# A change to a kernel

A Trainium2 kernel in raw Bass. Each change is traced through the code before it is run; then its result is given, and at the end why.

## The inputs

From the reference program:

~~~python
D_MODEL = 1024
BATCH = 1
SEQ = 1024
DEPTH = 2
QBLOCK = 128
WINDOW = 128
EPS = 1e-6
ROPE_THETA = 10000.0
MLA_HEADS = D_MODEL // 128
MLA_Q_RANK = D_MODEL // 4
MLA_KV_RANK = D_MODEL // 8
MLA_NOPE = 64
MLA_ROPE = 32
MLA_V = 64
SWA_HEADS = D_MODEL // 128
SWA_KV_HEADS = SWA_HEADS // 4
SWA_HEAD_DIM = 64
FOX_HEADS = D_MODEL // 64
FOX_HEAD_DIM = 64
FOX_WIDTH = FOX_HEADS * FOX_HEAD_DIM
FORGET_BIAS_INIT = 2.0
EVEN_WIDTH = MLA_HEADS * MLA_V + SWA_HEADS * SWA_HEAD_DIM
EVEN_SPLITS = (MLA_Q_RANK, MLA_KV_RANK, MLA_ROPE, SWA_HEADS * SWA_HEAD_DIM,
               SWA_KV_HEADS * SWA_HEAD_DIM, SWA_KV_HEADS * SWA_HEAD_DIM, EVEN_WIDTH)
ODD_SPLITS = (FOX_WIDTH, FOX_WIDTH, FOX_WIDTH, FOX_HEADS, FOX_WIDTH)
N_EVEN = (DEPTH + 1) // 2
N_ODD = DEPTH // 2
DEPTH_2 = 1
MIX_WIDTH = D_MODEL
MLSTM_WIDTH = D_MODEL // 2
MLSTM_HEADS = 4
MLSTM_HEAD_DIM = MLSTM_WIDTH // MLSTM_HEADS
CHUNK = 64
CONV_WIDTH = 4
POOL_WIDTH = MIX_WIDTH - MLSTM_WIDTH
MEM_LEN = 256
def setup_inputs(seed=0):
    out = dict(first_inputs(seed))
    for name, value in second_inputs(seed + 1).items():
        if name != "x":
            out[name + "_2"] = value
    return out
def setup_inputs(seed=0):
    import zlib
    import numpy as np
    out = dict(_drawn_inputs(seed))
    spreads = {}
    factors = {'e_g_in': 3.056,
     'e_g_q_a': 8.0,
     'e_g_kv_a': 8.0,
     'e_sinks': 36.514,
     'b_i_2': 64.0,
     'head_norm_g_2': 4.912,
     'router_bias_2': 2.912,
     'ln_moe_b_2': 2.853,
     'o_g_in': 8.0,
     'o_b_f': 5.364,
     'pool_scale_2': 3.677}
    for name, (base, spread) in spreads.items():
        noise = np.random.default_rng([zlib.crc32(name.encode()), seed]).standard_normal(out[name].shape)
        drawn = base * np.exp(spread * noise) if base else spread * noise
        out[name] = __import__('jax').numpy.asarray(drawn.astype(out[name].dtype))
    for name, factor in factors.items():
        out[name] = (out[name] * factor).astype(out[name].dtype)
    return out
~~~

## The kernel

This version passes the check below. Parts that the changes do not touch are left out, as marked.

~~~python
from contextlib import ExitStack
import concourse.bass as bass
from concourse import mybir
F32 = mybir.dt.float32
BF16 = mybir.dt.bfloat16
I32 = mybir.dt.int32
U32 = mybir.dt.uint32
ALU = mybir.AluOpType
ACT = mybir.ActivationFunctionType
AXX = mybir.AxisListType.X
MUL, ADD, SUB, MAX, MIN = ALU.mult, ALU.add, ALU.subtract, ALU.max, ALU.min
S = 1024
# ... lines 13 to 42 left out
KW = 256
class Event:
    def __init__(self, sem, base=0):
        self.sem, self.base, self.n = sem, base, 0
    def block(self, n):
        at = self.n
        self.n += n
        return at
    def again(self, n=0):
        at = self.block(n)
        return Event(self.sem, self.base + at)
# ... lines 54 to 60 left out
    def wait_ge(self, event, value):
        if value > self.seen.get(id(event), 0):
            self.eng.wait_ge(event.sem, event.base + value)
            self.seen[id(event)] = value
# ... lines 65 to 72 left out
def program(nc, x, positions, e_g_in, e_w_in, e_g_q_a, e_w_q_up, e_g_kv_a, e_w_kv_up, e_sinks, e_w_out,
# ... lines 74 to 78 left out
    with ctx:
# ... lines 80 to 83 left out
        PS = ctx.enter_context(nc.psum_tensor("banks", [128, 4096], F32))
# ... lines 85 to 103 left out
        HT = area(32 * KW).rearrange("p (k s) -> p k s", k=8)
# ... lines 105 to 107 left out
        XB = [area(4 * KW) for _ in range(3)]
# ... lines 109 to 115 left out
        def bank(b, n=1):
            return PS[:, 512 * b:512 * (b + n)]
        def cols(buf, t):
            return buf[:, :, 128 * t:128 * t + 128]
        def tiled(buf, k):
            return buf.rearrange("p (k c) -> p k c", k=k)
# ... lines 122 to 127 left out
        def mm(o, a, b, start, stop):
            return pe.matmul(o, a, b, start=start, stop=stop)
# ... lines 130 to 146 left out
        w_g2 = tiled(weights("gates of swa", 2, 1), 8)
# ... lines 148 to 163 left out
        P = Waits(pe)
# ... lines 165 to 294 left out
        def pe_entry():
            P.wait_ge(d_c, 16)
            for i in range(NT + 2):
# ... lines 298 to 304 left out
                if 1 <= i <= NT:
# ... lines 306 to 311 left out
                    for k in range(NK):
                        m = mm(bank(6 + t % 2)[:, 0:416], HT[:, k, 128 * t:128 * t + 128], wA[:, k, :], k == 0, k == 7)
# ... lines 314 to 327 left out
        def act_entry():
            act_entry_squares(0)
            act_entry_squares(1)
            for i in range(NT + 2):
# ... lines 332 to 339 left out
                if i < NT:
                    C.wait_ge(x_turned, 2 * i + 1)
                    act.activation(HT[:, 0:4, 128 * i:128 * i + 128], tiled(bank(4), 4), ACT.Copy).then_inc(ht_a.sem, 1)
# ... lines 343 to 352 left out
        def dve_entry():
# ... lines 354 to 358 left out
            for i in range(NT + 3):
# ... lines 360 to 369 left out
                if i < NT:
                    V.wait_ge(x_turned, 2 * i + 2)
                    vec.tensor_copy(HT[:, 4:8, 128 * i:128 * i + 128], tiled(bank(5), 4)).then_inc(ht_v.sem, 1)
# ... lines 373 to 482 left out
        at8 = [stats(8) for _ in range(6)]
# ... lines 484 to 585 left out
        def dve_pairs(st, largest, gate, gate_ready, filler):
            for s in range(st.n + 2):
                if s < st.n:
                    largest(s)
                if 1 <= s <= st.n:
                    i = s - 1
                    p, t, a8 = i // 8, i % 8, at8[i % 6]
                    V.wait_ge(ex_done, st.ex + 2 * i + 2)
                    vs(vec.reciprocal(a8[:, 4:6], a8[:, 2:4]))
# ... lines 595 to 598 left out
                    vec.tensor_tensor(tiled(st.GR[:, i % 4, :], 2), tiled(gate(p, t), 2),
                                      a8[:, 4:6].rearrange("p (h c) -> p h c", c=1).to_broadcast([128, 2, 64]),
# ... lines 601 to 617 left out
        def act_gate(src, u, free):
            C.wait_ge(gate_done, free)
            act.activation(GE[u % 2][:, 0:128], src, ACT.Tanh, scale=0.5).then_inc(f_a.sem, 1)
        def dve_gate(dst, src, u, f):
            V.wait_ge(f_a, f)
            vec.scalar_tensor_tensor(dst, GE[u % 2][:, 0:128], 1.0, src, ADD, MUL).then_inc(gate_done.sem, 1)
        GT = [tiled(XB[0], 8), tiled(XB[1], 8)]
# ... lines 625 to 637 left out
        def pe_mla_unit(q, u):
# ... lines 639 to 641 left out
            else:
                landed(P, "gates of mla")
                for k in range(NK):
                    m = mm(mla_bank(q, u)[:, 0:128], HT[:, k, 128 * n:128 * n + 128], w_g1[:, k, 128 * q:128 * q + 128],
# ... lines 646 to 663 left out
        def act_mla_unit(q, u):
# ... lines 665 to 672 left out
            else:
                act_gate(zb[:, 0:128], 8 * q + n, mla.g + 8 * q + n - 1)
        def act_mla_filler(s):
            if s < 24:
                for u in MLA_STEPS[s % 8]:
                    act_mla_unit(s // 8 + 1, u)
        def dve_mla_unit(q, u):
            kind, n = MLA_UNITS[u]
            if kind == "g":
                dve_gate(GT[q % 2][:, n, :], mla_bank(q, u)[:, 0:128], 8 * q + n, mla.fa + 10 * q + u + 1)
        def dve_mla_filler(s):
            if s < 24:
                for u in MLA_STEPS[s % 8]:
                    dve_mla_unit(s // 8 + 1, u)
        def pe_mla_scores(s):
            p, t = s // 8, s % 8
            n = 128 * (t + 1)
            P.wait_ge(f_a, mla.fa + 10 * p + 5)
            for h in range(2):
                P.wait_ge(ex_done, mla.ex + 2 * s - 1 + h)
                sc = bank(2 * h, 2)
                for b in range(0, n, 512):
                    w = min(512, n - b)
                    mm(sc[:, b:b + w], QT8[0:96, 2 * p + h, 128 * t:128 * t + 128], KA[2 * (p % 2) + h][0:96, b:b + w], True,
                       b + w != n)
                mm(sc[:, n - 128:n], identb[:, :], maskq[:, :], False, True).then_inc(s_done.sem, 1)
        def pe_mla():
            for u in range(4, 10):
                pe_mla_first(u)
            meet(P, queries_over)
            P.wait_ge(f_a, mla.fa + 9)
            P.wait_ge(gate_done, mla.g + 7)
            pe_pairs(mla, pe_mla_scores, lambda p, h, b: VM[:, b, 64 * (2 * p + h):64 * (2 * p + h) + 64], pe_mla_filler)
        def act_mla_exponentials(s):
            n, a8 = 128 * (s % 8 + 1), at8[s % 6]
            for h in range(2):
                C.wait_ge(mx_done, mla.mx + 2 * s + h + 1)
                if 2 * s + h >= 3:
                    i, h_ = divmod(2 * s + h - 3, 2)
                    mla.turned(C, ("p", i, h_, i % 8 // 4))
                act.activation(mla.weights(s, h)[:, 0:n], bank(2 * h, 2)[:, 0:n], ACT.Exp, bias=a8[:, h:h + 1],
                               accum_out=a8[:, 2 + h:3 + h]).then_inc(ex_done.sem, 1)
        def act_mla():
            meet(C, queries_over)
            for u in range(10):
                act_mla_unit(0, u)
            act_pairs(mla, act_mla_exponentials, act_mla_filler)
        def dve_mla_largest(s):
            n, a8 = 128 * (s % 8 + 1), at8[s % 6]
            for h in range(2):
                V.wait_ge(s_done, mla.s + 2 * s + h + 1)
                vec.tensor_reduce(a8[:, h:h + 1], bank(2 * h, 2)[:, 0:n], AXX, MAX, negate=True).then_inc(mx_done.sem, 1)
        def dve_mla():
            meet(V, queries_over)
            for u in range(10):
                dve_mla_unit(0, u)
            dve_pairs(mla, dve_mla_largest, lambda p, t: GT[p % 2][:, t, :], lambda p, t: mla.g + 8 * p + t + 1, dve_mla_filler)
        KS = [scr(0, 1024), scr(4, 1024)]
        VS = tiled(scr(8, 1024), 8)
        QS = [scr(12, 1024), scr(16, 1024)]
        SW = [scr(20 + 2 * i, 512) for i in range(4)]
        PW = [scr(28 + 2 * i, 512) for i in range(8)]
        GRS = [tiled(scr(44, 512), 4), tiled(XB[2][:, 512:1024], 4)]
        GRTS = scr(46, 512)
        DM = CST[:, C_DM:C_DM + 256]
        sw_added, sw_max, sw_exp = event("window_masked"), event("window_max"), event("window_exponentials")
        sw_turned, sw_out, sw_pv, sw_gated = event("window_turned"), event("window_turned_out"), event("window_values"), event("window_gated")
        ws_done, sw_gr = event("window_scores"), event("window_gates_by_sums")
        for e in (sw_added, sw_max, sw_exp, ws_done, sw_gr):
            e.block(32)
        for e in (sw_pv, sw_gated):
            e.block(8)
        sw_turned.block(40)
        sw_out.block(40)
        swa_f, swa_fa, swa_g = f_pe.block(50), f_a.block(50), gate_done.block(32)
        swa_over = over(sw_gated, sw_out, f_a, gate_done, sw_turned, sw_pv)
        SWA_FIRST = [("k", 0, 0), ("k", 0, 1)] + [("v", 0, t) for t in range(8)] + [("q", 0, 0), ("q", 0, 1)]
        SWA_STEPS = [[("g", s // 8, s % 8)] + ([("q", s // 8 + 1, s % 8 // 5)] if s < 24 and s % 8 in (2, 5) else []) for s in range(32)]
        SWA_UNITS = SWA_FIRST + [u for step in SWA_STEPS for u in step]
        def swa_gates(n):
# ... lines 753 to 758 stand in the diff
            kind, q, j = unit
            if kind == "k":
                for k in range(NK):
                    m = mm(bank(b), w_skv[:, k, 0:128], HT[:, k, 512 * j:512 * j + 512], k == 0, k == 7)
            elif kind == "v":
                for k in range(NK):
                    m = mm(bank(b)[:, 0:128], HT[:, k, 128 * j:128 * j + 128], w_skv[:, k, 128:256], k == 0, k == 7)
            elif kind == "q":
                landed(P, "queries of swa")
                for k in range(NK):
                    m = mm(bank(b), w_sq[:, k, 128 * q:128 * q + 128], HT[:, k, 512 * j:512 * j + 512], k == 0, k == 7)
            else:
                landed(P, "gates of swa")
                for k in range(NK):
                    m = mm(bank(b)[:, 0:128], HT[:, k, 128 * j:128 * j + 128], w_g2[:, k, 128 * q:128 * q + 128], k == 0, k == 7)
            m.then_inc(f_pe.sem, 1)
        def act_swa_unit(unit, b):
            kind, q, j = unit
            C.wait_ge(f_pe, swa_f + SWA_UNITS.index(unit) + 1)
            if kind == "k":
                for g in range(2):
                    for h in range(2):
                        m = act.activation(KS[g][64 * h:64 * h + 64, 512 * j:512 * j + 512],
                                           bank(b)[64 * g:64 * g + 64, :], ACT.Copy)
                m.then_inc(f_a.sem, 1)
            elif kind == "v":
                act.activation(VS[:, j, :], bank(b)[:, 0:128], ACT.Copy, scale=0.5).then_inc(f_a.sem, 1)
            elif kind == "q":
                C.wait_ge(ws_done, 8 * (q - 1))
                act.activation(QS[q % 2][:, 512 * j:512 * j + 512], bank(b), ACT.Copy, scale=0.125).then_inc(f_a.sem, 1)
            else:
                act_gate(bank(b)[:, 0:128], 8 * q + j, swa_g + 8 * q + j - 1)
        def dve_swa_unit(unit, b):
            kind, q, j = unit
            if kind == "g":
                V.wait_ge(sw_gr, 8 * (q - 1))
                dve_gate(GT[q % 2][:, j, :], bank(b)[:, 0:128], 8 * q + j, swa_fa + SWA_UNITS.index(unit) + 1)
        swa_turn = {}
        for s in range(32 + 3):
            if 1 <= s <= 32:
                swa_turn["p", s - 1] = len(swa_turn)
            if s >= 6 and s % 4 == 2:
                swa_turn["o", s // 4 - 1] = len(swa_turn)
        def swa_steps(s):
            return SWA_STEPS[s] if s < 32 else []
        def pe_swa():
            meet(P, mla_over)
            landed(P, "keys of swa")
            for n, unit in enumerate(SWA_FIRST):
                pe_swa_unit(unit, 6 + n % 2, n - 1)
            for s in range(32 + 3):
                if s < 32:
# ... lines 811 to 818 stand in the diff
                               KS[p // 2][64 * h:64 * h + 64, k0:k0 + 256 - lo], True, True)
                    m.then_inc(ws_done.sem, 1)
                if s >= 5 and s % 4 == 1:
                    g = s // 4 - 1
                    p = g // 2
                    P.wait_ge(sw_out, swa_turn["p", s - 2] + 1)
                    P.wait_ge(sw_gated, g)
                    for i in range(4 * g, 4 * g + 4):
                        t = i % 8
                        blocks = [1] if t == 0 else [0, 1]
                        for c in blocks:
                            for h in range(2):
                                m = mm(bank(6)[64 * h:64 * h + 64, 128 * (i % 4):128 * (i % 4) + 128],
                                       VS[:, t - 1 + c, 64 * (p // 2):64 * (p // 2) + 64],
# ... lines 833 to 839 stand in the diff
                    tb, sw3 = bank(4 + k % 2), tiled(SW[i % 4], 2)
                    P.wait_ge(sw_exp, i + 1)
                    P.wait_ge(sw_out, k - 1)
                    for h in range(2):
                        for c in ([1] if i % 8 == 0 else [0, 1]):
# ... lines 845 to 851 stand in the diff
                    P.wait_ge(sw_gr, 4 * g + 4)
                    P.wait_ge(sw_out, k - 1)
                    for m_ in range(4):
                        m = tr(bank(4 + k % 2)[:, 128 * m_:128 * m_ + 128], GRS[g % 2][:, m_, :])
                    m.then_inc(sw_turned.sem, 1)
        def act_swa():
            meet(C, mla_over)
            for n, unit in enumerate(SWA_FIRST):
                act_swa_unit(unit, 6 + n % 2)
            for s in range(32 + 3):
                if s < 32:
                    lo = 128 if s % 8 == 0 else 0
                    sw3, a8 = tiled(SW[s % 4], 2), at8[s % 6]
                    C.wait_ge(sw_max, s + 1)
                    for h in range(2):
                        act.activation(sw3[:, h, lo:256], sw3[:, h, lo:256], ACT.Exp, bias=a8[:, h:h + 1],
# ... lines 868 to 874 stand in the diff
                    k = swa_turn["p", i]
                    C.wait_ge(sw_turned, k + 1)
                    C.wait_ge(sw_pv, i // 4 - 1)
# ... lines 878 to 884 stand in the diff
                    C.wait_ge(sw_turned, k + 1)
                    C.wait_ge(sw_gated, g)
                    act.activation(GRTS, bank(4 + k % 2), ACT.Copy).then_inc(sw_out.sem, 1)
        def dve_swa():
            meet(V, mla_over)
            for s in range(32 + 4):
# ... lines 891 to 897 stand in the diff
                    for h in range(2):
                        m = vec.scalar_tensor_tensor(sw3[:, h, lo:256], DM[:, lo:256], -2.0 ** -(2 * p + h + 1),
                                                     sc[:, 512 * h + lo:512 * h + 256], MUL, ADD)
                    m.then_inc(sw_added.sem, 1)
                    V.wait_ge(sw_added, s + 1)
                    vs(vec.tensor_reduce(a8[:, 0:2], sw3[:, :, lo:256], AXX, MAX))
                    vs.done()
                    vs(vec.tensor_tensor(a8[:, 0:2], a8[:, 0:2], snk[:, 2 * p:2 * p + 2], MAX))
                    vs.done()
                    vs(vec.tensor_tensor(a8[:, 2:4], snk[:, 2 * p:2 * p + 2], a8[:, 0:2], SUB))
                    vec.tensor_scalar(a8[:, 0:2], a8[:, 0:2], -1.0, None, MUL).then_inc(sw_max.sem, 1)
                if 1 <= s <= 32:
                    a8 = at8[(s - 1) % 6]
                    V.wait_ge(sw_exp, s)
                    vs(vec.tensor_tensor(a8[:, 4:6], a8[:, 4:6], a8[:, 2:4], ADD))
                    vs.done()
                    vs(vec.reciprocal(a8[:, 6:8], a8[:, 4:6]))
                if 2 <= s <= 33:
                    i = s - 2
                    p, t, a8 = i // 8, i % 8, at8[i % 6]
                    V.wait_ge(gate_done, swa_g + i + 1)
                    if i >= 8:
                        V.wait_ge(sw_turned, swa_turn["o", i // 4 - 2] + 1)
                    vs.done()
                    vec.tensor_tensor(tiled(GRS[i // 4 % 2][:, i % 4, :], 2), tiled(GT[p % 2][:, t, :], 2),
                                      a8[:, 6:8].rearrange("p (h c) -> p h c", c=1).to_broadcast([128, 2, 64]),
                                      MUL).then_inc(sw_gr.sem, 1)
                if s >= 7 and s % 4 == 3:
                    g = s // 4 - 1
                    V.wait_ge(sw_pv, g + 1)
                    V.wait_ge(sw_out, swa_turn["o", g] + 1)
# ... lines 929 to 935 stand in the diff
            load_k(w_skv, wi[:, 928:1184], d_w[1])
            load_k(w_g2, wi[:, 1696:2208], d_w[2])
            Y.wait_ge(pv_done, mla.pv + 8)
            load_k(w_sq, wi[:, 416:928], d_w[0])
            load_k(w_o1[0], e_w_out[0][:, 0:512], d_w[3])
            Y.wait_ge(f_pe, swa_f + swa_queries(3))
            load_k(w_o1[1], e_w_out[0][:, 512:1024], d_w[0])
        class Step:
            def __init__(self, sq):
                self.eps, self.pow, self.xn = eps_done.block(NT), pow_done.block(NT), xn_done.block(NT)
                self.sq = sq_done.block(NT) if sq else None
                self.turn, self.a, self.v = x_turned.block(2 * NT), ht_a.block(NT), ht_v.block(NT)
                self.proj, self.res = proj_done.block(NT), res_done.block(NT)
        def load_tile(src, t, st):
            d = d_x[t % 3]
            load(XB[t % 3], src[128 * t:128 * t + 128, :], d)
        def x_landed(eng, base, t):
            eng.wait_ge(d_x[t % 3], base[t % 3] + 16 * (t // 3 + 1))
        def x_block():
            return [d.block(16 * n) for d, n in zip(d_x, (3, 3, 2))]
        x_entry = x_block()
        def pe_out(st, w, names, before, more=None, ahead=None):
            meet(P, before)
            for n in names:
                landed(P, n)
            for i in range(NT + 2):
                if i < NT:
                    sb = bank(2 * (i % 2), 2)
                    P.wait_ge(res_done, st.res + i - 1)
                    for n in range(2):
                        for k in range(NK):
                            m = mm(sb[:, 512 * n:512 * n + 512], OT[:, k, 128 * i:128 * i + 128], w[n][:, k, :], k == 0, k == 7)
                    m.then_inc(proj_done.sem, 1)
                elif i == NT and ahead is not None:
                    ahead()
                if 1 <= i <= NT:
                    P.wait_ge(xn_done, st.xn + i)
                    P.wait_ge(ht_a, st.a + i - 1)
                    P.wait_ge(ht_v, st.v + i - 1)
                    turn_tile(XN[(i - 1) % 2], x_turned)
                if i >= 2 and more is not None:
                    P.wait_ge(ht_a, st.a + i - 1)
                    P.wait_ge(ht_v, st.v + i - 1)
                    more(i - 2)
        def act_turned(st, t):
            C.wait_ge(x_turned, st.turn + 2 * t + 1)
            act.activation(HT[:, 0:4, 128 * t:128 * t + 128], tiled(bank(4), 4), ACT.Copy).then_inc(ht_a.sem, 1)
        def dve_turned(st, t):
            V.wait_ge(x_turned, st.turn + 2 * t + 2)
            vec.tensor_copy(HT[:, 4:8, 128 * t:128 * t + 128], tiled(bank(5), 4)).then_inc(ht_v.sem, 1)
        def act_out_rms(st, before, stored):
            meet(C, before)
            for i in range(NT + 1):
                if i < NT:
                    C.wait_ge(res_done, st.res + i + 1)
                    C.wait_ge(x_turned, st.turn + 2 * i - 2)
                    if stored is not None and i >= 2:
                        C.wait_ge(d_sn[i % 2], stored[i % 2] + 16 * (i // 2))
                    act.activation(XN[i % 2], XB[i % 3], ACT.Square, scale=1.0 / 32.0,
                                   accum_out=ent[i % 3][:, 0:1]).then_inc(sq_done.sem, 1)
                if i >= 1:
                    act_turned(st, i - 1)
        def dve_out_rms(st, before, xb, gains):
            meet(V, before)
            for i in range(NT + 1):
                if i < NT:
                    s, buf = ent[i % 3], XB[i % 3]
                    V.wait_ge(proj_done, st.proj + i + 1)
                    x_landed(V, xb, i)
                    vec.tensor_tensor(buf, buf, bank(2 * (i % 2), 2), ADD).then_inc(res_done.sem, 1)
                if i >= 1:
                    dve_turned(st, i - 1)
                if i < NT:
                    V.wait_ge(sq_done, st.sq + i + 1)
                    vec.tensor_scalar(s[:, 1:2], s[:, 0:1], EPS, None, ADD).then_inc(eps_done.sem, 1)
                    V.wait_ge(d_g, gains)
                    V.wait_ge(pow_done, st.pow + i + 1)
                    vec.scalar_tensor_tensor(XN[i % 2], buf, s[:, 2:3], GN_O, MUL, MUL).then_inc(xn_done.sem, 1)
        def pool_rms(st):
            for i in range(NT):
# ... lines 1016 to 1058 left out
        def load_fox(p):
            wo_ = o_w_in[0]
            for j, at in enumerate((0, 1024, 2048, 3088)):
                load_k(fw[p][:, :, 128 * j:128 * j + 128], wo_[:, at + 128 * p:at + 128 * p + 128], d_w[(1, 3)[p % 2]])
# ... lines 1063 to 1090 left out
        def pe_forget(n):
            for k in range(NK):
                m = mm(bank(6 + n)[0:16, :], WF[:, k, 0:16], HT[:, k, 512 * n:512 * n + 512], k == 0, k == 7)
# ... lines 1094 to 1099 left out
        def pe_fox_unit(q, j):
            landed(P, f"fox {q}")
            zb = fox_bank(q, j)
            if j < 4:
                w, n = j // 2, j % 2
                for k in range(NK):
                    m = mm(zb, fw[q][:, k, 128 * w:128 * w + 128], HT[:, k, 512 * n:512 * n + 512], k == 0, k == 7)
            else:
                for half in range(2):
                    t = 2 * (j - 4) + half
                    for k in range(NK):
                        m = mm(zb[:, 256 * half:256 * half + 256], HT[:, k, 128 * t:128 * t + 128], fw[q][:, k, 256:512],
# ... lines 1112 to 1165 left out
        def act_fox_exponentials(s):
            n, a8 = 128 * (s % 8 + 1), at8[s % 6]
            for h in range(2):
                C.wait_ge(mx_done, fox.mx + 2 * s + h + 1)
                w = fox.weights(s, h)[:, 0:n]
                act.activation(w, w, ACT.Exp, bias=a8[:, h:h + 1], scale=-1.0, accum_out=a8[:, 2 + h:3 + h]).then_inc(ex_done.sem, 1)
# ... lines 1172 to 1182 left out
        def dve_fox_largest(s):
            p, n, a8 = s // 8, 128 * (s % 8 + 1), at8[s % 6]
            V.wait_ge(d_aug[p % 2], 32 * (p // 2 + 1))
            for h in range(2):
# ... lines 1187 to 1189 left out
                vec.tensor_tensor_reduce(fox.weights(s, h)[:, 0:n], NB[p % 2][:, h, 0:n], bank(2 * h, 2)[:, 0:n], 1.0, BIG,
                                         ADD, MIN, a8[:, h:h + 1]).then_inc(mx_done.sem, 1)
# ... lines 1192 to 1232 left out
        class Units:
# ... lines 1234 to 1241 left out
            def bank(self, key):
                return bank(6 + self.of[key][0] % 2)
            def free(self, key):
# ... lines 1245 to 1313 left out
        def load_mix(h):
            for j in range(4):
                at = 512 * j + 128 * h
                load_k(mw[h][:, :, 128 * j:128 * j + 128], w_in_2[0][:, at:at + 128], d_w[turns[h]])
# ... lines 1318 to 1345 left out
        def pe_mix_qk(h, w, n):
            landed(P, f"mix {h}")
            zb = mix.free(("qk"[w], h, n))
            for k in range(NK):
                m = mm(zb, mw[h][:, k, 128 * w:128 * w + 128], HT[:, k, 512 * n:512 * n + 512], k == 0, k == 7)
            m.then_inc(f_pe.sem, 1)
        def pe_mix_vo(h, t):
            zb = mix.free(("vo", h, t))
            for k in range(NK):
                m = mm(zb[:, 0:256], HT[:, k, 128 * t:128 * t + 128], mw[h][:, k, 256:512], k == 0, k == 7)
            m.then_inc(f_pe.sem, 1)
        def pe_mix_wb(h):
            P.wait_ge(gate_step, 7)
            for n in range(2):
                mm(mix.free(("wb", h, n)), SEL[0:4, 128 * h:128 * h + 128], T1[0:4, 512 * n:512 * n + 512], True,
# ... lines 1361 to 1452 left out
        def pe_mix_gates(n):
            gb = mix.free(("ig", n))
            for k in range(NK):
                m = mm(gb[0:36, :], WF[:, k, :], HT[:, k, 512 * n:512 * n + 512], k == 0, k == 7)
# ... lines 1457 to 1462 left out
        def pe_mix_gates_2():
# ... lines 1464 to 1469 left out
            mm(mix.free("so")[:, 0:32], ones_r[:, 0:128], SO4[0:4, :], True, True).then_inc(f_pe.sem, 1)
# ... lines 1471 to 1704 left out
        def pe_pools(s):
            for piece in POOLS.get(s, ()):
                g = piece[1]
                if piece[0] == "u":
                    n = piece[2]
                    landed(P, "pools")
                    ub = mix.free(piece)
                    for k in range(NK):
                        m = mm(ub, w_pin[:, k, 128 * g:128 * g + 128], HT[:, k, 512 * n:512 * n + 512], k == 0, k == 7)
                    m.then_inc(f_pe.sem, 1)
                else:
                    landed(P, "pool mix")
                    P.wait_ge(pool_in, 4 - g)
                    for n in range(2):
                        mm(mix.free(("pm", g, n)), w_pmix[:, g, :], UM[g % 2][:, 512 * n:512 * n + 512], True,
# ... lines 1720 to 1767 left out
        def dve_out_ln(st, before, xb, gains, stored, per=16):
# ... lines 1769 to 1791 left out
        def act_out_ln(st, before, ahead=None):
# ... lines 1793 to 1864 left out
        def pe_cross_keys(j, c):
            landed(P, f"memory {j}")
            kb = xu.free(("k", j, c))
# ... lines 1868 to 1880 left out
        def pe_cross():
# ... lines 1882 to 1886 left out
            for j in range(2):
                landed(P, f"memory {2 + j}")
                for t in range(2):
                    vb = xu.free(("v", j, t))
# ... lines 1891 to 1893 left out
            for j in range(2):
                landed(P, f"cross {j}")
                for c in range(4):
                    for n in range(2):
                        qb = xu.free(("q", j, c, n))
                        for k in range(NK):
                            m = mm(qb, wq[j][:, k, 128 * c:128 * c + 128], HT[:, k, 512 * n:512 * n + 512], k == 0, k == 7)
# ... lines 1901 to 1903 left out
            for s in range(NT + 3):
                if s < NT:
                    P.wait_ge(xe_done, s - 1)
                    sc = bank(2 * (s % 2), 2)
                    for h in range(4):
                        for k in range(2):
                            m = mm(sc[:, 256 * h:256 * h + 256], OT[:, 2 * h + k, 128 * s:128 * s + 128], KX[:, 2 * h + k, :],
# ... lines 1911 to 1946 left out
        def act_cross():
# ... lines 1948 to 1958 left out
            for s in range(NT + 3):
# ... lines 1960 to 1964 left out
                if s < NT:
                    C.wait_ge(xm_done, s + 1)
                    C.wait_ge(px_turned, 2 * s - 2)
                    sc, e = bank(2 * (s % 2), 2), ent8[s % 3]
                    for h in range(4):
                        m = act.activation(PX[s % 2][:, 256 * h:256 * h + 256], sc[:, 256 * h:256 * h + 256], ACT.Exp,
# ... lines 1971 to 2051 left out
        def pe_route(t):
            P.wait_ge(d_r, 48)
            for k in range(NK):
                m = mm(bank(6)[:, 16 * t:16 * t + 16], HT[:, k, 128 * t:128 * t + 128], RW[:, k, :], k == 0, k == 7)
# ... lines 2056 to 2432 left out
        def pe_all():
            for e in range(16):
                wb, wd = tiled(WR[e % 2], 8), tiled(WD[e % 2], 2)
                P.wait_ge(fb_w[e % 2], 48 * (e // 2 + 1))
                for t in range(NT):
# ... lines 2438 to 2442 left out
                    for k in range(NK):
                        m = mm(bank(6 + i % 2), HT[:, k, 128 * t:128 * t + 128], wb[:, k, :], k == 0, k == 7)
# ... lines 2445 to 2655 left out
~~~

## The check

Each version is built for the chip and then run in the instruction-level simulator with its race detector on. The run must end, and the outputs must be finite and agree with the reference within bounds. A version can fail by a data race, a semaphore race, a deadlock, NaN or inf, wrong values, a read of memory that it has not written, or a refusal by the build. The simulator fills memory that was never written with NaN and refuses most reads of bytes that still belong to an earlier tile. The race detector takes semaphore waits and drains, with what follows from them, as order. Queue order serves between TensorE's matmuls and transposes, except in the row-tile case below; on another engine it does not order a compute instruction's write after an earlier compute instruction's read, whatever the distance. It also counts as data races, when nothing orders them, two engines on one PSUM bank and 32-partition quadrant, reads included; two matmuls from different row tiles of one tiling mode into one bank and quadrant; and two Pool instructions in which different Q7 cores both read or both write the same 16 partitions, the cores being counted from each operand's start partition. A wait on an engine's compute instruction covers its earlier compute instructions. Most reads of SBUF or PSUM bytes last written under another tensor's name are refused, padding included.

## Change 1, to the kernel above

~~~diff
--- before.py
+++ after.py
@@ -753,6 +753,8 @@
             return len([u for u in SWA_UNITS[:max(n, 0)] if u[0] == "g"])
         def swa_queries(p):
             return SWA_UNITS.index(("q", p, 1)) + 1
+        def swa_bank(unit):
+            return (7, 2, 3)[SWA_UNITS.index(unit) % 3]
         def pe_swa_unit(unit, b, free):
             P.wait_ge(f_a, swa_fa + free)
             P.wait_ge(gate_done, swa_g + swa_gates(free))
@@ -811,8 +813,8 @@
                     p, t = s // 8, s % 8
                     lo = 128 if t == 0 else 0
                     k0 = 128 * t - 128 + lo
-                    sc = bank(2 * (s % 2), 2)
-                    P.wait_ge(sw_added, s - 1)
+                    sc = bank(0, 2)
+                    P.wait_ge(sw_added, s)
                     P.wait_ge(f_a, swa_fa + swa_queries(p))
                     for h in range(2):
                         m = mm(sc[:, 512 * h + lo:512 * h + 256], QS[p % 2][64 * h:64 * h + 64, 128 * t:128 * t + 128],
@@ -833,7 +835,7 @@
                                        PW[i % 8][:, 256 * h + 128 * c:256 * h + 128 * c + 128], c == blocks[0], c == 1)
                     m.then_inc(sw_pv.sem, 1)
                 for unit in swa_steps(s)[:1]:
-                    pe_swa_unit(unit, 7, SWA_UNITS.index(unit))
+                    pe_swa_unit(unit, swa_bank(unit), SWA_UNITS.index(unit) - 2)
                 if 1 <= s <= 32:
                     i = s - 1
                     k = swa_turn["p", i]
@@ -845,7 +847,7 @@
                             m = tr(tb[:, 256 * h + 128 * c:256 * h + 128 * c + 128], sw3[:, h, 128 * c:128 * c + 128])
                     m.then_inc(sw_turned.sem, 1)
                 for unit in swa_steps(s)[1:]:
-                    pe_swa_unit(unit, 7, SWA_UNITS.index(unit))
+                    pe_swa_unit(unit, swa_bank(unit), SWA_UNITS.index(unit) - 2)
                 if s >= 6 and s % 4 == 2:
                     g = s // 4 - 1
                     k = swa_turn["o", g]
@@ -868,7 +870,7 @@
                                        accum_out=a8[:, 4 + h:5 + h])
                     act.activation(a8[:, 2:4], a8[:, 2:4], ACT.Exp).then_inc(sw_exp.sem, 1)
                 for unit in swa_steps(s)[:1]:
-                    act_swa_unit(unit, 7)
+                    act_swa_unit(unit, swa_bank(unit))
                 if 1 <= s <= 32:
                     i = s - 1
                     lo = 128 if i % 8 == 0 else 0
@@ -878,7 +880,7 @@
                     act.activation(tiled(PW[i % 8], 2)[:, :, lo:256], tiled(bank(4 + k % 2), 2)[:, :, lo:256],
                                    ACT.Copy).then_inc(sw_out.sem, 1)
                 for unit in swa_steps(s)[1:]:
-                    act_swa_unit(unit, 7)
+                    act_swa_unit(unit, swa_bank(unit))
                 if s >= 6 and s % 4 == 2:
                     g = s // 4 - 1
                     k = swa_turn["o", g]
@@ -891,7 +893,7 @@
                 if s < 32:
                     p, t = s // 8, s % 8
                     lo = 128 if t == 0 else 0
-                    sc, sw3, a8 = bank(2 * (s % 2), 2), tiled(SW[s % 4], 2), at8[s % 6]
+                    sc, sw3, a8 = bank(0, 2), tiled(SW[s % 4], 2), at8[s % 6]
                     V.wait_ge(ws_done, s + 1)
                     if s >= 4:
                         V.wait_ge(sw_turned, swa_turn["p", s - 4] + 1)
@@ -929,7 +931,7 @@
                     vec.tensor_tensor(OT[:, 4 + g // 2, 512 * (g % 2):512 * (g % 2) + 512], bank(6), GRTS,
                                       MUL).then_inc(sw_gated.sem, 1)
                 for unit in swa_steps(s):
-                    dve_swa_unit(unit, 7)
+                    dve_swa_unit(unit, swa_bank(unit))
         def sp_window():
             wi = e_w_in[0]
             Y.wait_ge(f_pe, swa_f)
~~~

### Trace

1. Hunks in order.
- Hunk 1 adds `swa_bank(unit)`, giving 7, 2 or 3 by `SWA_UNITS.index(unit) % 3`.
- Hunk 2 (PE) fixes the scores at `bank(0, 2)` instead of alternating 0-1 and 2-3. The wait becomes `sw_added >= s`, not `s - 1`.
- Hunks 3 and 4 (PE) give step units `swa_bank(unit)` and `free = index - 2`; before, bank 7 and `index`.
- Hunks 5 and 6 (ACT) read step units from `swa_bank(unit)`.
- Hunk 7 (DVE) reads scores from `bank(0, 2)`.
- Hunk 8 (DVE) passes `swa_bank(unit)` to the gate read.

2. Unit numbering. `SWA_FIRST` has 2 + 8 + 2 = 12 units, indices 0 to 11, in banks `6 + n % 2`, so unit 10 is in bank 6 and unit 11 in bank 7. The steps add 32 gates and 6 queries (s = 2, 5, 10, 13, 18, 21), making 50, which agrees with `f_pe.block(50)`. Step 0: unit 12, bank 7. Step 1: unit 13, bank 2. Step 2: gate 14 in bank 3 and query 15 in bank 7. Step 3: unit 16, bank 2. Step 31: unit 49, 49 % 3 = 1, bank 2. All tuples are distinct, so `index` gives one answer on all three engines. PE, ACT and DVE agree on the bank.

3. Scores in banks 0-1. Is the old content read before PE overwrites it? DVE's two `scalar_tensor_tensor` reads end in `m.then_inc(sw_added.sem, 1)`, one per step. At s = 1 PE waits for 1, which is step 0's reads. At s = 9 it waits for 9, steps 0 to 8. At s = 31 it waits for 31, steps 0 to 30. The increment is on the h = 1 read and a wait covers the engine's earlier instructions. DVE waits `ws_done >= s + 1` before reading. With one buffer the count needed is exactly `s`; the hunk supplies it.

4. Row tiles. The h = 0 scores use partitions 0-63 into bank 0 and h = 1 uses 64-127 into bank 1, since the column offset is `512 * h`. The two row tiles never share a bank, and across steps each bank keeps its own row tile, with the `sw_added` wait between. Closed.

5. Reuse of the unit banks. What does `free = index - 2` guarantee? `pe_swa_unit` waits `f_a >= swa_fa + free` and `gate_done >= swa_g + swa_gates(free)`: units 0 to index - 3 read by ACT, and every gate among them read by DVE. In the rotation the previous tenant is unit index - 3. Unit 15 (bank 7): free 13, covers unit 12 and its gate, `swa_gates(13)` = 1. Unit 16 (bank 2): free 14, `swa_gates(14)` = 2, so DVE's read of unit 13 is over. Unit 18 has tenant 15, a query, read only by ACT: `f_a >= 16` covers it. Unit 49: free 47, tenant 46, a gate, counted. The last tenant is always released.

6. The change of scheme at unit 12. It writes bank 7, whose last tenant is unit 11, not unit 9. Its own wait is only free = 10, which does not cover unit 11. Is anything else in front? In step 0 PE first runs `P.wait_ge(f_a, swa_fa + swa_queries(p))`, and `swa_queries(0)` = 11 + 1 = 12. So ACT has finished reading units 0 to 11 before PE goes on to unit 12. A query has no DVE read. The suspicion is closed by that line. The `Waits` wrapper then drops the smaller wait, harmlessly, because 12 has been seen.

7. Entry of banks 2 and 3. Unit 13 (s = 1) writes bank 2, and unit 14 (s = 2) bank 3. Earlier these held MLA scores for h = 1. PE has `meet(P, mla_over)`, whose contents are left out. Independently, PE's wait `f_a >= swa_fa + 12` follows ACT's MLA exponentials in ACT's order, and those waited on `mx_done` for DVE's reductions of the same banks. Both readers are behind PE. Closed.

8. Two engines on one bank. In a gate bank, ACT's Tanh reads after `f_pe`. DVE's `dve_gate` waits `f_a >= swa_fa + index + 1` before it reads the same columns, so the two reads do not overlap. PE's next write there waits for `gate_done`. Banks 2 and 3 now hold no scores, so a score read by DVE in banks 0-1 cannot meet a Tanh in 2 or 3. Transposes stay in 4-5 and values in 6. No conflict appears.

9. Did the old, stronger unit wait protect anything else? `GE[u % 2]`: ACT waits `gate_done >= swa_g + 8q + j - 1`, freeing the slot used two gates back. `QS[q % 2]`: ACT waits `ws_done >= 8 * (q - 1)`. `GT[q % 2]`: DVE waits `sw_gr >= 8 * (q - 1)`. Banks 4-5: PE waits `sw_out >= k - 1`. Bank 6 at s = 5: the last tenant is unit 10, read before `f_a` reached 12; later groups wait `sw_gated >= g`. `VS` and `KS` are written by units below 12, also behind that wait. `PW` and `SW` have their own waits on `sw_pv` and `sw_turned`. Each resource has its own guard.

10. Deadlock. PE's scores at step s need DVE's head of step s - 1. That head needs `ws_done >= s` (PE step s - 1), `sw_turned` for step s - 5, and DVE's tail of step s - 2. The tail needs ACT's gate of step s - 2, hence ACT's exponentials of that step (DVE head s - 2) and PE's unit of step s - 2. Where (s - 2) % 4 == 3 it also needs `sw_pv`, issued by PE two steps earlier, and the "o" copy, issued by ACT one step earlier. ACT's gate waits for DVE gates up to step s - 4. All point backwards. At s = 8, `swa_queries(1)` needs the query unit issued at step 5. No cycle.

11. Semaphore counting. No increment is added or moved. `f_pe` still rises in unit order on PE, `f_a` in the same order on ACT (`[:1]` then `[1:]`) and `gate_done` in gate order on DVE. No new producer meets a wait.

12. Exit. The output projection writes banks 0 to 3 after a `meet`. The last readers of banks 2 and 3 are now ACT and DVE for the late gates. `swa_over` lists `f_a` and `gate_done`, taken after their blocks of 50 and 32, and `sw_gated`, which follows every score read on DVE.

13. Legality and space. A query unit fills 512 fp32 columns, one bank; gates take 128. Scores use columns 0-255 of banks 0 and 1. TensorE writes PSUM, ACT and DVE read it, as the Trainium skill's PSUM page permits. No tensor is added.

14. Weighing. No fault was found. The riskiest access is unit 12's write to bank 7 over unit 11, with a nominal wait two units too short; the step 0 wait on `swa_queries(0)` = 12 closes it. The rotation distance of three matches `index - 2`, and the single score buffer matches `sw_added >= s`. The forecast is a pass.

Verdict before the run: it passes the check (chance of passing: 94 in 100).

### Result

The version passed the check. It also gave the right result on a Trainium2 chip.

## Why change 1 passed

A near version failed with a data race:

~~~text
PsumBankConflict: PSUM bank conflict (core 0): Activation READ(banks) and the earlier PE WRITE(banks) both use PSUM bank 7, partitions 0-31, and nothing orders them: the earlier instruction is PE instruction #1220 and engine Activation is only synchronized with PE instructions through #1210.
Prior Instruction I-2008 :  PE Matmult out=[dt.float32@banks_set+3712:[[4096, 128], [1, 128]]] in=[dt.float32@arena_set+28160:[[52920, 128], [1, 128]], dt.float32@arena_set+7296:[[52920, 128], [1, 128]]] start_tensor_calc=False stop_tensor_calc=True tile_size=(128, 128) tile_position=(0, 0)  update:S[filler_projected]++1
[cut]
~~~

From that version to this one (the hunks that bear on the fault; 4 others are left out):

~~~diff
--- before.py
+++ after.py
@@ -754,8 +754,7 @@
         def swa_queries(p):
             return SWA_UNITS.index(("q", p, 1)) + 1
-        def swa_part(n):
-            two = SWA_UNITS[n][0] == "g" and SWA_UNITS[n - 1][0] == "g"
-            return 128 * (swa_gates(n) % 2), n - 1 if two else n
-        def pe_swa_unit(unit, b, free, at=0):
+        def swa_bank(unit):
+            return (7, 2, 3)[SWA_UNITS.index(unit) % 3]
+        def pe_swa_unit(unit, b, free):
             P.wait_ge(f_a, swa_fa + free)
             P.wait_ge(gate_done, swa_g + swa_gates(free))
@@ -774,6 +773,5 @@
                 landed(P, "gates of swa")
                 for k in range(NK):
-                    m = mm(bank(b)[:, at:at + 128], HT[:, k, 128 * j:128 * j + 128], w_g2[:, k, 128 * q:128 * q + 128],
-                           k == 0, k == 7)
+                    m = mm(bank(b)[:, 0:128], HT[:, k, 128 * j:128 * j + 128], w_g2[:, k, 128 * q:128 * q + 128], k == 0, k == 7)
             m.then_inc(f_pe.sem, 1)
         def act_swa_unit(unit, b):
@@ -792,12 +790,10 @@
                 act.activation(QS[q % 2][:, 512 * j:512 * j + 512], bank(b), ACT.Copy, scale=0.125).then_inc(f_a.sem, 1)
             else:
-                at = swa_part(SWA_UNITS.index(unit))[0]
-                act_gate(bank(b)[:, at:at + 128], 8 * q + j, swa_g + 8 * q + j - 1)
+                act_gate(bank(b)[:, 0:128], 8 * q + j, swa_g + 8 * q + j - 1)
         def dve_swa_unit(unit, b):
             kind, q, j = unit
             if kind == "g":
                 V.wait_ge(sw_gr, 8 * (q - 1))
-                at = swa_part(SWA_UNITS.index(unit))[0]
-                dve_gate(GT[q % 2][:, j, :], bank(b)[:, at:at + 128], 8 * q + j, swa_fa + SWA_UNITS.index(unit) + 1)
+                dve_gate(GT[q % 2][:, j, :], bank(b)[:, 0:128], 8 * q + j, swa_fa + SWA_UNITS.index(unit) + 1)
         swa_turn = {}
         for s in range(32 + 3):
@@ -818,6 +814,6 @@
                     lo = 128 if t == 0 else 0
                     k0 = 128 * t - 128 + lo
-                    sc = bank(2 * (s % 2), 2)
-                    P.wait_ge(sw_added, s - 1)
+                    sc = bank(0, 2)
+                    P.wait_ge(sw_added, s)
                     P.wait_ge(f_a, swa_fa + swa_queries(p))
                     for h in range(2):
@@ -840,6 +836,5 @@
                     m.then_inc(sw_pv.sem, 1)
                 for unit in swa_steps(s)[:1]:
-                    at, free = swa_part(SWA_UNITS.index(unit))
-                    pe_swa_unit(unit, 7, free, at)
+                    pe_swa_unit(unit, swa_bank(unit), SWA_UNITS.index(unit) - 2)
                 if 1 <= s <= 32:
                     i = s - 1
@@ -876,5 +871,5 @@
                     act.activation(a8[:, 2:4], a8[:, 2:4], ACT.Exp).then_inc(sw_exp.sem, 1)
                 for unit in swa_steps(s)[:1]:
-                    act_swa_unit(unit, 7)
+                    act_swa_unit(unit, swa_bank(unit))
                 if 1 <= s <= 32:
                     i = s - 1
~~~

Bank reuse is the fragile place. Each step unit takes `(7, 2, 3)[SWA_UNITS.index(unit) % 3]`, so the previous tenant is three units back. `SWA_UNITS.index(unit) - 2` makes PE wait on `f_a` and `gate_done` until units 0 to index - 3 are read: unit 15 waits with 13, which covers unit 12. Moving the scores to `bank(0, 2)` frees banks 2 and 3, and `P.wait_ge(sw_added, s)` guards the single score pair. Unit 12 over unit 11 in bank 7 is held by `swa_queries(0)` = 12.

The near version also shortened the wait (`n - 1` when a gate follows a gate), but kept both gates in bank 7, in alternate 128-column slots. Disjoint columns are no protection: the check, and the skill page on PSUM, go by bank and quadrant. The message's output offset 3712 is 7 × 512 + 128, columns 128-255 of bank 7, with `start_tensor_calc=False stop_tensor_calc=True`, so it is the k = 7 matmul of a gate in those columns. Activation was synchronized only through PE #1210, not #1220. Likely it was the Tanh of the preceding gate, which reads columns 0-127. With the new rotation, a unit and its two predecessors lie in three different banks once the steps are under way.

The trace in hindsight. The forecast was right. Step 5 decided it: with three banks, `free = index - 2` releases exactly the tenant at index - 3. Step 6 covered the change of scheme at unit 12, where its own 10 falls two short of the needed 12 and `swa_queries(0)` supplies it. Step 3 closed the single score pair. Step 12 rests on left-out lines, since `over` and the arguments of `pe_out` are not printed; step 7 names `meet` as left out but closes by ACT's order and `mx_done`. The pass settles, for the simulator, step 10's absence of a deadlock and the exit ordering in step 12; the chip gave the right result in its own run.

To carry over. When a change lets PE project ahead while another engine still reads the last result, check that the two results lie in different PSUM banks or quadrants, not only different columns, and that PE's waits cover the reads of the bank's previous tenant, including at the first unit after the numbering changes.
